# Two-layer mixing block with attention branches and a product-key expert layer

A Trainium2 kernel in Tile, and a series of changes to it. Each change is traced through the code, then its result is given.

The kernel runs one block on 256 tokens of width 2048: a pooling branch and sparse attention, then a memory cell and a second attention, then a product-key expert layer and a final norm. `stream` loads a weight block by DMA into a `wr` tile and splits it into a high tile `wh` and a low tile `wl`; `TensorE` multiplies high and low parts in three passes that accumulate in PSUM, and `VectorE` and `ScalarE` evacuate the sums. In the expert phase `route` and `g_quad` jobs are interleaved with `u_pair` matmuls, the results of `g_quad` and `u_pair` go through DRAM tiles, and `a_group` with `v_mm` accumulates the output in eight PSUM banks. No semaphore is written by hand: the scheduler orders reads and writes of each tile, and a tile waits for a free slot of its tag before its first write.

## The inputs

The reference program's inputs, by name, type and shape:

~~~text
x: float32 [1, 256, 2048]
norm_w: float32 [1, 2048]
w_in: float32 [1, 2048, 9264]
pool_mix: float32 [1, 4, 256, 256]
pool_scale: float32 [1, 1024]
cmp_pe_k: float32 [1, 32, 128]
cmp_w1_k: float32 [1, 32, 128, 256]
cmp_w2_k: float32 [1, 256, 128]
cmp_pe_v: float32 [1, 32, 128]
cmp_w1_v: float32 [1, 32, 128, 256]
cmp_w2_v: float32 [1, 256, 128]
w_pool_out: float32 [1, 1024, 2048]
w_nsa_out: float32 [1, 2048, 2048]
w_merge: float32 [1, 2048, 4096]
b_merge: float32 [1, 4096]
w_out: float32 [1, 2048, 2048]
final_norm_w: float32 [2048]
norm1_w_2: float32 [1, 2048]
w_in_2: float32 [1, 2048, 6160]
fox_f_bias_2: float32 [1, 8]
mlstm_conv_w_2: float32 [1, 4, 1024]
mlstm_conv_b_2: float32 [1, 1024]
mlstm_i_bias_2: float32 [1, 4]
mlstm_f_bias_2: float32 [1, 4]
fox_out_norm_w_2: float32 [1, 1024]
mlstm_out_norm_w_2: float32 [1, 1024]
w_out_2: float32 [1, 2048, 2048]
norm2_w_2: float32 [1, 2048]
peer_w_q_2: float32 [1, 2048, 2048]
peer_keys_2: float32 [1, 2, 128, 128]
peer_u_2: float32 [1, 16384, 2048]
peer_v_2: float32 [1, 16384, 2048]
final_norm_w_2: float32 [2048]
~~~

## The kernel

This version passes the check below. Parts that the changes do not touch are left out, as marked.

~~~python
from contextlib import ExitStack
import numpy as np
import concourse.bass as bass
import concourse.tile as tile
from concourse import mybir
F32 = mybir.dt.float32
F32R = mybir.dt.float32r
I32 = mybir.dt.int32
U32 = mybir.dt.uint32
AF = mybir.ActivationFunctionType
ALU = mybir.AluOpType
AX = mybir.AxisListType
P = 128
T = 256
D = 2048
KC = 16
EPS = 1e-6
NEG = -1e30
LOWEST = -3.4028234e38
DH_SCALE = 128 ** -0.5
MIX_ORDER = (0, 1, 2, 3, 8, 9, 10, 11, 4, 5, 6, 7, 12, 13, 14, 15)
def _t_blocks(w):
    k, n = w.shape
    a = w.reshape(k // 1024, 8, P, n // P, P)
    return np.ascontiguousarray(a.transpose(3, 0, 2, 1, 4)).reshape(n // P, k // 1024, P, 1024)
def _n_blocks(w):
    k, n = w.shape
    a = w.reshape(k // 256, 2, P, n // 512, 512)
    return np.ascontiguousarray(a.transpose(3, 0, 2, 1, 4)).reshape(n // 512, k // 256, P, 1024)
def _cols(v):
    return np.ascontiguousarray(v.reshape(-1, P).T)
def _prep(inp):
# ... lines 33 to 94 left out
    a["c_ccos"] = np.ascontiguousarray(np.tile(np.concatenate([cc, cc], 0), (1, 4)).astype(f32))
    a["c_csin"] = np.ascontiguousarray(np.tile(np.concatenate([-sc, sc], 0), (1, 4)).astype(f32))
# ... lines 97 to 107 left out
    a["c_iota"] = np.tile(np.arange(P, dtype=f32), (P, 1))
# ... lines 109 to 112 left out
def emit(tc, I, out):
    nc = tc.nc
    ve, se, te, dma = nc.vector, nc.scalar, nc.tensor, nc.sync.dma_start
    mult, add, sub, amax = ALU.mult, ALU.add, ALU.subtract, ALU.max
    es = ExitStack()
    def pool(stack, name, bufs=1, psum=False, **kw):
        if psum:
            kw["space"] = bass.MemoryType.PSUM
        return stack.enter_context(tc.tile_pool(name=name, bufs=bufs, **kw))
    cp = pool(es, "const")
    ws = pool(es, "stream")
    pad = ws.tile([P, 16], F32, name="pad")
    nc.gpsimd.memset(pad, 0.0)
    def const(key, pl=None):
        ap = I[key]
        t = (pl or cp).tile(list(ap.shape), F32, name="k_" + key)
        dma(t, ap)
        return t
    def ahead(mark, extra=800):
        return tc.high_priority(tc.cur_priority - mark + extra)
    def split(src, hi, lo, eng=None):
        se.activation(hi, src, AF.Copy)
        (eng or ve).tensor_tensor(lo, src, hi.bitcast(F32), op=sub)
    def split_scaled(src, scale, hi, lo):
        se.activation(hi, src, AF.Copy, scale=scale)
        ve.scalar_tensor_tensor(lo, src, scale, hi.bitcast(F32), op0=mult, op1=sub)
    NRAW, NHL = 4, 3
    on_pool = [0, 1, 0]
    more, turn = [], [0, 0]
    def raw_tile():
        turn[0] += 1
        if more and turn[0] % 2:
            return more[0].tile([P, 1024], F32, tag="wr", bufs=more[1], name="wr")
        return ws.tile([P, 1024], F32, tag="wr", bufs=NRAW, name="wr")
    def stream(src):
        n = src.shape[-1]
        r = raw_tile()
        dma(r[:, :n], src)
        turn[1] += 1
        pl, nb = (more[0], more[2]) if more and turn[1] % 5 in (1, 3) else (ws, NHL)
        h = pl.tile([P, 1024], F32R, tag="wh", bufs=nb, name="wh")
        l = pl.tile([P, 1024], F32R, tag="wl", bufs=nb, name="wl")
        on_pool[2] += 1
        eng = nc.gpsimd if on_pool[2] % on_pool[1] < on_pool[0] else ve
        split(r[:, :n], h[:, :n], l[:, :n], eng)
        return h, l
    def mm3(out_, ah, al, bh, bl, start, stop):
        te.matmul(out_, ah, bh, start=start, stop=False, skip_group_check=True)
        te.matmul(out_, ah, bl, start=False, stop=False, skip_group_check=True)
        te.matmul(out_, al, bh, start=False, stop=stop, skip_group_check=True)
    mm_pool = []
    def mmtile(name="mm"):
        return mm_pool[0].tile([P, 512], F32, tag="mm", bufs=mm_pool[1], name=name)
    first, between = [], []
    def dense_half(pt, w, n, hf, x, start, stop):
        h, l = first.pop() if first else stream(w[n, hf])
        for i in range(3):
            for k in range(8):
                kk, s = hf * 8 + k, slice(k * P, k * P + P)
                te.matmul(pt, (l if i == 2 else h)[:, s], x.lo(kk) if i == 1 else x.hi(kk),
                          start=start and i == 0 and k == 0, stop=stop and i == 2 and k == 7, skip_group_check=True)
        if between:
            f, c = between.pop(0)
            f(c)
    def pair_P(w, n2, x, nh=2):
        pt = mmtile()
        for a in range(2):
            for hf in range(nh):
                dense_half(pt[:, T * a:T * a + T], w, 2 * n2 + a, hf, x, hf == 0, hf == nh - 1)
        return pt.rearrange("p (a t) -> p a t", a=2)
    def pair_T(dst, w, n2, x, r=None, nh=2):
        pt = pair_P(w, n2, x, nh)
        if r is None:
            se.activation(dst, pt, AF.Copy)
        else:
            ve.tensor_tensor(dst, pt, two(r), op=mult)
        return dst
    def dense_N(w, n, x):
        pts = [mmtile("mmn") for _ in range(2)]
        for c in range(8):
            h, l = stream(w[n, c])
            for k in range(2):
                kk, s = c * 2 + k, slice(k * 512, k * 512 + 512)
                for tt in range(2):
                    ts = slice(tt * P, tt * P + P)
                    mm3(pts[tt], x.hi(kk)[:, ts], x.lo(kk)[:, ts], h[:, s], l[:, s], kk == 0, kk == 15)
        return pts
    def two(r):
        return r[:, None, :].to_broadcast([r.shape[0], 2, T])
    sy = pool(es, "sy")
    pad2 = sy.tile([P, 16], F32, name="pad2")
    nc.gpsimd.memset(pad2, 0.0)
    es_x = ExitStack()
    sx = pool(es_x, "sx")
    SW = 4160
    def big(i, dt):
        pl = sy if i in (0, 2, 3) else sx
        return pl.tile([P, SW], dt, tag=f"S{i}", name=f"S{i}")
    def act3(t, n=KC):
        return t[:, :n * T].rearrange("p (k t) -> p k t", k=n)
    class Parts:
        def __init__(self, *tiles):
            self.t = [t[:, :16 * T].rearrange("p (k i t) -> p k i t", k=8, i=2) for t in tiles]
        def both(self, kk):
            return self.t[kk // 8][:, kk % 8].rearrange("p i t -> p (i t)")
        def part(self, kk, i):
            if isinstance(kk, int):
                return self.t[kk // 8][:, kk % 8, i]
            a = kk.start // 8
            return self.t[a][:, kk.start - 8 * a:kk.stop - 8 * a, i]
        def hi(self, kk):
            return self.part(kk, 0)
        def lo(self, kk):
            return self.part(kk, 1)
    def parts(*slots):
        return Parts(*(big(i, F32R) for i in slots))
    es_a = ExitStack()
    pa = pool(es_a, "pa")
    mm_pool[:] = pool(es_a, "psm", psum=True), 3
    psa = pool(es_a, "psa", psum=True)
    def aux(i, name):
        return psa.tile([P, 512], F32, tag=f"x{i}", bufs=1, name=name)
# ... lines 235 to 248 left out
    kr0 = pa.tile([P, 2, T], F32, tag="rraw", bufs=2, name="kr0")
# ... lines 250 to 252 left out
    def rstd_of(dst, ss, scale):
# ... lines 254 to 257 left out
        v, y = (cp.tile([P, T], F32, tag=f"rs{i}", bufs=1, name=f"rs{i}")[:, :c] for i in range(2))
# ... lines 259 to 265 left out
    def sum_rows(pt, acc):
        for a in range(2):
            te.matmul(pt[:, :T], ones, acc[:, a], start=a == 0, stop=a == 1)
        return pt[:, :T]
    def per_token(r, pl, pt, name):
        rn = pl.tile([P, 2], F32, name=name)
        for tt in range(2):
            te.transpose(pt[:, P * tt:P * tt + P], r[:, P * tt:P * tt + P], ident)
        ve.tensor_copy(rn, pt[:, :T].rearrange("p (a c) -> p a c", a=2)[:, :, 0])
        return rn
    r0 = pa.tile([P, T], F32, name="r0")
    acc = pa.tile([P, 2, T], F32, tag="rraw", bufs=2, name="acc0")
    for c in range(8):
        sq = acc if c == 0 else pa.tile([P, 2, T], F32, tag="rsw", bufs=2, name="sq0")
# ... lines 280 to 282 left out
    rstd_of(r0, sum_rows(aux(0, "ss0"), acc), 1.0 / D)
    r0n = per_token(r0, pa, aux(1, "r0T"), "r0n")
    cosT, sinT = const("c_cos", pa), const("c_sin", pa)
    ve.tensor_tensor(cosT, cosT, r0, op=mult)
    ve.tensor_tensor(sinT, sinT, r0, op=mult)
    cmask, cok = const("c_cmask", pa), const("c_cok", pa)
    mask = const("c_mask")
    kv_h, kv_l = big(4, F32R), big(5, F32R)
# ... lines 291 to 293 left out
    for t in kcT:
        nc.gpsimd.memset(t.bitcast(F32), 0.0)
    def rope_pair(w, n2, dst_hi, dst_lo, shape=None):
        raw = pair_T(pa.tile([P, 2, T], F32, tag="rraw", bufs=2, name="rraw"), w, n2, xn)
        sw = pa.tile([P, 2, T], F32, tag="rsw", bufs=2, name="rsw")
        dma(sw[0:64], raw[64:128])
        dma(sw[64:128], raw[0:64])
        ve.tensor_tensor(raw, raw, two(cosT), op=mult)
        ve.tensor_tensor(sw, sw, two(sinT), op=mult)
        ve.tensor_tensor(raw, raw, sw, op=add)
        split(raw if shape is None else shape(raw), dst_hi, dst_lo)
    vcN = [pa.tile([16, 4, P], F32R, name=f"vcN{i}") for i in range(2)]
    es_p = ExitStack()
    pp = pool(es_p, "pp")
    es_c = ExitStack()
    pc = pool(es_c, "pc")
    pe = {s: const("pe_" + s, pc) for s in "kv"}
    w2 = {s: const("w2_" + s, pc) for s in "kv"}
    ccos, csin = const("c_ccos", pc), const("c_csin", pc)
    icnt = const("c_icnt", pp)
    pscale = const("pool_scale", pp)
    kb_h, kb_l = big(2, F32R), big(3, F32R)
    kbs = {s: [t[:, 1920 * i:1920 * i + 1920].rearrange("p (l c) -> p l c", l=32) for t in (kb_h, kb_l)]
           for i, s in enumerate("kv")}
    def cmp_blocks(s):
        kr = pc.tile([P, 4, T], F32, tag="kr", bufs=1, name="kr")
        for n2 in range(2):
            d = kr[:, 2 * n2:2 * n2 + 2]
            if (s, n2) == ("k", 0):
                ve.tensor_tensor(d, kr0, two(r0), op=mult)
            else:
                pair_T(d, I[f"w_{s}cr"], n2, xn, r0)
        kb = pc.tile([P, 32, 60], F32, tag="kb", bufs=1, name="kb")
        for j in range(4):
            for a in range(2):
                src = kr[:, j].rearrange("p (c b) -> p b c", b=16)[:, :, a:a + 15]
                ve.tensor_tensor(kb[:, 16 * a:16 * a + 16, 15 * j:15 * j + 15], src,
                                 pe[s][:, 16 * a:16 * a + 16, None].to_broadcast([P, 16, 15]), op=add)
        split(kb, kbs[s][0], kbs[s][1])
    def cmp_start(s):
        pt = aux(0, "cmp")
        def part(c):
            h, l = stream(I["w1_" + s][c])
            for i in range(4):
                ll, sl = 4 * c + i, slice(i * 256, i * 256 + 256)
                mm3(pt[:60, :256], kbs[s][0][:, ll], kbs[s][1][:, ll], h[:, sl], l[:, sl], ll == 0, ll == 31)
        between.extend((part, c) for c in range(8))
        return pt
    def cmp_hidden(pt):
        while between:
            f, c = between.pop(0)
            f(c)
        hd = pc.tile([60, 256], F32, tag="hd", bufs=2, name="hd")
        se.activation(hd, pt[:60, :256], AF.Silu)
        return hd
    def cmp_out(s, hd):
# ... lines 350 to 352 left out
        hdT = pc.tile([P, 2, 60], F32, tag="hdT", bufs=2, name="hdT")
        ve.tensor_copy(hdT, pt2[:, :128].rearrange("p (f c) -> p f c", f=2)[:, :, :60])
        if s == "k":
# ... lines 356 to 358 left out
            raw = pc.tile([P, 60], F32, name="kcraw")
            ve.tensor_copy(raw, pt3[:, :60])
            sw = pc.tile([P, 60], F32, name="kcsw")
# ... lines 362 to 365 left out
            ve.tensor_tensor(raw, raw, sw, op=add)
            split(raw.rearrange("p (j n) -> p j n", j=4), kcT[0][:, :, 0:15], kcT[1][:, :, 0:15])
        else:
            pt3 = aux(1, "vcN")
            for j in range(4):
                for f in range(2):
                    te.matmul(pt3[:15, P * j:P * j + P], hdT[:, f, 15 * j:15 * j + 15], w2[s][:, f],
                              start=f == 0, stop=f == 1, skip_group_check=True)
            for t in vcN:
                nc.gpsimd.memset(t.bitcast(F32), 0.0)
            split(pt3[:15].rearrange("p (j n) -> p j n", j=4), vcN[0][:15], vcN[1][:15])
    yp = sx.tile([P, 8, T], F32, tag="S6", name="yp")
    mixs = []
    def pool_group(g):
        u = [pp.tile([P, 2, 16 + T], F32, tag=f"u{i}", bufs=1, name=f"u{i}") for i in range(3)]
        for t in u:
            nc.gpsimd.memset(t[:, :, 0:16], 0.0)
        pair_T(u[0][:, :, 16:], I["w_up"], g, xn, r0)
        cur = u[0]
# ... lines 385 to 389 left out
        m = pp.tile([P, 2, T], F32, tag="pm", bufs=1, name="pm")
        ve.tensor_tensor(m, cur[:, :, 16:], icnt[:, g:g + 1].to_broadcast([P, 2, T]), op=mult)
        ve.tensor_tensor(m, m, u[0][:, :, 16:], op=sub)
        mh = pp.tile([P, 2, T], F32R, tag="pmh", bufs=1, name="pmh")
        ml = pp.tile([P, 2, T], F32R, tag="pml", bufs=1, name="pml")
        split(m, mh, ml)
        gp = pp.tile([P, 2, T], F32, tag="gp", bufs=1, name="gp")
        pair_T(gp, I["w_gp"], g, xn, r0)
        se.activation(gp, gp, AF.Silu)
        if g % 2 == 0:
            mixs[:] = stream(I["mix"][g // 2])
        ptz = psa.tile([P, 512], F32, tag="s", bufs=2, name="mixz")
        for dh in range(2):
            for ct in range(2):
                s = slice((g % 2) * 512 + ct * 256 + dh * P, (g % 2) * 512 + ct * 256 + dh * P + P)
                mm3(ptz[:, T * dh:T * dh + T], mixs[0][:, s], mixs[1][:, s], mh[:, ct], ml[:, ct], ct == 0, ct == 1)
        for dh in range(2):
            ve.scalar_tensor_tensor(yp[:, 2 * g + dh], ptz[:, T * dh:T * dh + T], pscale[:, 2 * g + dh:2 * g + dh + 1],
                                    gp[:, dh], op0=mult, op1=mult)
    def keys_pair(b, w, n2):
        o = [t[:, 2 * n2:2 * n2 + 2, 16:].rearrange("p j (a b c) -> p j a b c", a=2, b=2)[:, :, :, b] for t in kT]
        rope_pair(I[w], n2, o[0], o[1], lambda r: r.rearrange("p j (a c) -> p j a c", a=2))
    def values(b, w):
        for tt, pt in enumerate(dense_N(I[w], 0, xn)):
            split_scaled(pt, r0n[:, tt:tt + 1], vN[0][:, tt, b], vN[1][:, tt, b])
# ... lines 415 to 431 left out
    ptg = aux(0, "gb")
    h, l = stream(I["w_gb"])
    for k in range(KC):
        s = slice(48 * k, 48 * k + 48)
        mm3(ptg[:48, :T], h[:, s], l[:, s], xn.hi(k), xn.lo(k), k == 0, k == KC - 1)
    gbT = pp.tile([48, T], F32, tag="pm", bufs=1, name="gbT")
# ... lines 438 to 441 left out
    gates = pa.tile([P, 2, 48], F32, name="gates")
# ... lines 443 to 453 left out
    def q_pair(n2):
        rope_pair(I["w_q"], n2, qring[:, n2 % 4, 0], qring[:, n2 % 4, 1])
    def gn_pair(n2):
        v = og[:, 2 * n2:2 * n2 + 2]
        pair_T(v, I["w_gn"], n2, xn, r0)
        t = pq.tile([P, 2, T], F32, tag="th", bufs=1, name="th")
        se.activation(t, v, AF.Tanh, scale=0.5)
        ve.scalar_tensor_tensor(v, t, 1.0, v, op0=add, op1=mult)
    def nsa_unit(j, qt):
        nb = qt + 1
        mx = pq.tile([P, 12], F32, tag="mx", bufs=2, name="mx")
        ls = pq.tile([P, 12], F32, tag="ls", bufs=2, name="ls")
        sc = pq.tile([P, 4, 16], F32, tag="sc", bufs=2, name="sc")
# ... lines 467 to 471 left out
        if qt:
            cs = psa.tile([P, 64], F32, tag="c", bufs=1, name="cs")
# ... lines 474 to 477 left out
        for g in range(4):
            s = psa.tile([P, 512], F32, tag="s", bufs=2, name="s")
# ... lines 480 to 487 left out
            sm = pq.tile([P, 2, 2, P], F32, tag="sm", bufs=8, name="sm")
# ... lines 489 to 513 left out
        for i, (n, f, vh, vl) in enumerate(parts):
# ... lines 515 to 517 left out
            ph = pq.tile([P, 512], F32R, tag="ph", bufs=2, name="ph")
            pl = pq.tile([P, 512], F32R, tag="pl", bufs=2, name="pl")
            split(pt[:n], ph[:n], pl[:n])
            mm3(po, vh[:n], vl[:n], ph[:n], pl[:n], i == 0, i == len(parts) - 1)
        v = og[:, 4 * j:4 * j + 4, qt * P:qt * P + P]
        ve.scalar_tensor_tensor(v, po.rearrange("p (g c) -> p g c", g=4), 0.5, v, op0=mult, op1=mult)
    g0s, g1s = {}, {}
    def gate_pair(n2):
        for gs, off in ((g0s, 0), (g1s, 16)):
            g = gs[n2] = pg.tile([P, 2, T], F32, tag=f"g{off}", bufs=3, name=f"g{off}")
            pair_T(g, I["w_mg"], off // 2 + n2, xn, r0)
            for a in range(2):
                c = off + 2 * n2 + a
                se.activation(g[:, a], g[:, a], AF.Tanh, scale=0.5, bias=bmg[:, c:c + 1])
# ... lines 532 to 537 left out
    for j in range(4):
        mark = tc.cur_priority
        if j < 3:
            for n2 in range(2):
                q_pair(2 * j + 2 + n2)
            for n2 in range(2):
                gn_pair(2 * j + 2 + n2)
        else:
            for n2 in range(3):
                gate_pair(n2)
# ... lines 548 to 550 left out
    es_q.close()
    es_m = ExitStack()
    pm = pool(es_m, "pm")
    ypp = Parts(pm.tile([P, 16 * T + 16], F32R, name="ypp")[:, 16:])
    e8 = slice(0, 8)
    split(yp, ypp.hi(e8), ypp.lo(e8))
    on = parts(2, 4)
    for j in range(4):
        js = slice(4 * j, 4 * j + 4)
        split(og[:, js], on.hi(js), on.lo(js))
    mg = parts(5, 3)
    for n2 in range(8):
        g0, g1 = g0s[n2], g1s[n2]
        for g, w, x, nh in ((g0, "w_po", ypp, 1), (g1, "w_no", on, 2)):
            ve.scalar_tensor_tensor(g, g, 1.0, pair_P(I[w], n2, x, nh), op0=add, op1=mult)
        ve.tensor_tensor(g0, g0, g1, op=add)
        ns = slice(2 * n2, 2 * n2 + 2)
        split_scaled(g0, 0.5, mg.hi(ns), mg.lo(ns))
        if n2 < 5:
# ... lines 570 to 573 left out
    es_b = ExitStack()
    pb = pool(es_b, "pb")
    mm_pool[:] = pool(es_b, "psm2", psum=True), 3
    psa = pool(es_b, "psb", psum=True)
    def st(name):
        return psa.tile([P, 512], F32, tag="s", bufs=3, name=name)
    def nt(name):
        return psa.tile([P, 512], F32, tag="n", bufs=2, name=name)
    es_m = ExitStack()
    pm = pool(es_m, "pm2")
    fnw, n1w = const("fnw", pb), const("n1w", pb)
    fn1 = pb.tile([P, KC], F32, name="fn1")
# ... lines 586 to 591 left out
    acc1 = pm.tile([P, 2, T], F32, name="acc1")
    acc2 = pm.tile([P, 2, T], F32, name="acc2")
    for n2 in range(8):
        xs = x1[:, 2 * n2:2 * n2 + 2]
        ve.tensor_tensor(xs, pair_P(I["w_o"], n2, mg), xr[:, 2 * n2:2 * n2 + 2], op=add)
        s1 = acc1 if n2 == 0 else pm.tile([P, 2, T], F32, tag="s1", bufs=2, name="s1")
        s2_ = acc2 if n2 == 0 else pm.tile([P, 2, T], F32, tag="s2", bufs=2, name="s2")
# ... lines 599 to 608 left out
    r1 = pb.tile([P, T], F32, name="r1")
    rz = pb.tile([P, T], F32, name="rz")
# ... lines 611 to 617 left out
    rzh = pb.tile([P, 2], F32, name="rzh")
# ... lines 619 to 621 left out
    triu = pb.tile([P, T], F32R, name="triu")
    eyeR = pb.tile([P, P], F32R, name="eyeR")
    tmp = pc.tile([P, T], F32, tag="fsm", bufs=2, name="triu32")
# ... lines 625 to 629 left out
    gbias = pb.tile([P, 16], F32, name="gbias")
    dma(gbias, I["g_bias"].to_broadcast([P, 16]))
    gl = pb.tile([P, 2, 16], F32, name="gl")
    nlf = pb.tile([P, 2, 16], F32, name="nlf")
    nlh, nll, gih, gil = (pb.tile([P, 2, 16], F32R, name=n) for n in ("nlh", "nll", "gih", "gil"))
    def gate_logits():
# ... lines 636 to 640 left out
        gT = pb.tile([16, T], F32, name="gT")
# ... lines 642 to 650 left out
        t16 = pb.tile([P, 2, 16], F32, name="t16")
# ... lines 652 to 655 left out
    def bc(t, tt, c):
        return t[:, tt, c:c + 1].to_broadcast([P, P])
# ... lines 658 to 663 left out
    cell = sx.tile([P, 2, 4, 256], F32, tag="S6", name="cell")
    rden = pb.tile([P, 2, 4], F32, name="rden")
    def mem_values(nb):
        for tt, pt in enumerate(dense_N(I["z_mv"], nb, zn)):
            split_scaled(pt.rearrange("p (h c) -> p h c", h=2), rzn[:, tt:tt + 1],
                         va[0][:, tt, 2 * nb:2 * nb + 2, :256], va[1][:, tt, 2 * nb:2 * nb + 2, :256])
    def conv_pair(n2):
        xp = c_t[:, 3072:3072 + 520].rearrange("p (a t) -> p a t", a=2)
        nc.gpsimd.memset(xp[:, :, 0:4], 0.0)
        pair_T(xp[:, :, 4:], I["z_qk"], n2, zn, rz)
        for a in range(2):
            c = 2 * n2 + a
            y = qkc[:, c]
            ve.tensor_scalar(y, xp[:, a, 1:1 + T], convw[:, c, 0:1], convb[:, c:c + 1], op0=mult, op1=add)
            for j in range(1, 4):
                ve.scalar_tensor_tensor(y, xp[:, a, 1 + j:1 + j + T], convw[:, c, j:j + 1], y, op0=mult, op1=add)
    def mem_cell():
# ... lines 681 to 693 left out
        nb_ = pc.tile([P, 2, 2, 4], F32, name="nb_")
        ve.tensor_copy(nb_, pt[:, :16].rearrange("p (x c h) -> p x c h", x=2, c=2))
        nbt, nbl = nb_[:, 0], nb_[:, 1]
        mu = pc.tile([P, 2, 4], F32, name="mu")
        nmu = pc.tile([P, 2, 4], F32, name="nmu")
        mprev = pc.tile([P, 4], F32, name="mprev")
# ... lines 700 to 717 left out
        thr = pc.tile([P, 2, 4], F32, name="thr")
        ve.tensor_tensor(thr, nbt, mu, op=sub)
        se.activation(thr, thr, AF.Exp)
        inter = pc.tile([P, 4], F32, name="inter")
        ve.tensor_tensor(inter, mprev, mu[:, 1], op=sub)
        se.activation(inter, inter, AF.Exp)
        aw = pc.tile([P, 4], F32, name="aw")
# ... lines 725 to 728 left out
        den = pc.tile([P, 2, 4], F32, name="den")
        for hd in range(4):
            ptk = st("kN")
            te.transpose(ptk[:, :P], qkc[:, 4 + hd, :P], ident)
            kn = pc.tile([P, P], F32, tag="kn", bufs=1, name="kn")
            ve.tensor_scalar(kn, ptk[:, :P], aw[:, hd:hd + 1], None, op0=mult)
            knh = pc.tile([P, P], F32R, tag="knh", bufs=1, name="knh")
            knl = pc.tile([P, P], F32R, tag="knl", bufs=1, name="knl")
# ... lines 737 to 739 left out
            ch = pc.tile([P, 258], F32R, tag="ch", bufs=1, name="ch")
            cl = pc.tile([P, 258], F32R, tag="cl", bufs=1, name="cl")
            split(ptc[:, :258], ch, cl)
            for c in range(2):
# ... lines 744 to 749 left out
                sh = pc.tile([P, P], F32R, tag="sh", bufs=2, name="sh")
                sl = pc.tile([P, P], F32R, tag="sl", bufs=2, name="sl")
# ... lines 752 to 770 left out
    fo = pb.tile([P, 2, 8, P], F32, name="fo")
    lsum = pb.tile([P, 2, 8], F32, name="lsum")
    fss = pb.tile([P, 2, 8], F32, name="fss")
    css = pb.tile([P, 2, 4], F32, name="css")
    fv, fqk = {}, {}
    def fox_values(nb):
        fv[nb] = [pc.tile([P, 2, 512], F32R, tag=f"fv{i}", bufs=1, name=f"fv{i}") for i in range(2)]
        for tt, pt in enumerate(dense_N(I["z_fv"], nb, zn)):
            split_scaled(pt, rzn[:, tt:tt + 1], fv[nb][0][:, tt], fv[nb][1][:, tt])
    def fox_qk(n2):
        fqk[n2] = [pc.tile([P, 2, T], F32R, tag=f"fqk{i}", bufs=2, name=f"fqk{i}") for i in range(4)]
        for i, w, scale in ((0, "z_fq", DH_SCALE), (2, "z_fk", None)):
            t = pair_T(pc.tile([P, 2, T], F32, tag="fqt", bufs=1, name="fqt"), I[w], n2, zn, rz)
            if scale:
                split_scaled(t, scale, fqk[n2][i], fqk[n2][i + 1])
            else:
                split(t, fqk[n2][i], fqk[n2][i + 1])
    def fox_pair(n2):
        qh, ql, kh, kl = fqk[n2]
        fvh, fvl = fv[n2 // 2]
        for g in range(2):
            hd = 2 * n2 + g
            vs = slice(P * (hd % 4), P * (hd % 4) + P)
            for qt in range(2):
# ... lines 795 to 805 left out
                sm = pc.tile([P, T], F32, tag="fsm", bufs=2, name="fsm")
                mx = pc.tile([P, 1], F32, tag="fmx", bufs=3, name="fmx")
# ... lines 808 to 813 left out
                ph = pc.tile([P, T], F32R, tag="fph", bufs=2, name="fph")
                pl = pc.tile([P, T], F32R, tag="fpl", bufs=2, name="fpl")
# ... lines 816 to 821 left out
                sq = pc.tile([P, P], F32, tag="kn", bufs=1, name="fsq")
                se.activation(sq, po[:, :P], AF.Square, accum_out=fss[:, qt, hd:hd + 1])
    def fox_norm(h0, h1):
        n = h1 - h0
        v, r, t = (pc.tile([P, 2, n], F32, tag=f"fn{n}{i}", bufs=1, name="fn") for i in range(3))
        ve.reciprocal(v, lsum[:, :, h0:h1])
        ve.tensor_tensor(r, fss[:, :, h0:h1], v, op=mult)
        ve.tensor_tensor(r, r, v, op=mult)
        rstd_of(t, r, 1.0 / P)
        ve.tensor_tensor(fss[:, :, h0:h1], t, v, op=mult)
    def cell_norm(h0, h1):
        n = h1 - h0
        v, t = (pc.tile([P, 2, n], F32, tag=f"cn{n}{i}", bufs=1, name="cn") for i in range(2))
        ve.tensor_copy(v, css[:, :, h0:h1])
        rstd_of(t, v, 1.0 / 256)
        ve.tensor_copy(css[:, :, h0:h1], t)
    def out_gate(nb):
        for tt, pt in enumerate(dense_N(I["z_mo"], nb, zn)):
            sg = pc.tile([P, 2, 256], F32, tag="sg", bufs=1, name="sg")
            se.activation(sg, pt.rearrange("p (h c) -> p h c", h=2), AF.Tanh, scale=rzh[:, tt:tt + 1])
            for g in range(2):
                hd = 2 * nb + g
                co = cell[:, tt, hd]
                ve.scalar_tensor_tensor(co, sg[:, g], 1.0, co, op0=add, op1=mult)
                se.activation(sg[:, g], co, AF.Square, accum_out=css[:, tt, hd:hd + 1])
# ... lines 847 to 867 left out
    def mixed(kk, tile=nt):
        pt, at = tile("mxT"), MIX_ORDER.index(kk)
        for tt in range(2):
            if kk < 8:
                src, f = fo[:, tt, kk], fss[:, tt, kk:kk + 1]
            else:
                hd = (kk - 8) // 2
                src, f = cell[:, tt, hd, P * (kk % 2):P * (kk % 2) + P], css[:, tt, hd:hd + 1]
            ve.tensor_scalar(src, src, f, None, op0=mult)
            te.transpose(pt[:, P * tt:P * tt + P], src, ident)
        split_scaled(pt[:, :T], mixw[:, kk:kk + 1], mx_.hi(at), mx_.lo(at))
# ... lines 879 to 904 left out
    acc3 = pc.tile([P, 2, T], F32, name="acc3")
    vs_ = {}
    yacc = big(2, F32)[:, :2 * D].rearrange("p (a c) -> p a c", a=2)
    def to_rows(n2):
        pt = nt("x2N")
        for tt in range(2):
            for a in range(2):
                te.transpose(pt[:, T * tt + P * a:T * tt + P * a + P], x1[:, 2 * n2 + a, P * tt:P * tt + P], ident)
        se.activation(yacc[:, :, T * n2:T * n2 + T], pt.rearrange("p (a c) -> p a c", a=2), AF.Copy)
    def out_half(c, hf):
        if hf == 0:
            vs_[c] = mmtile()[:, :T]
        dense_half(vs_[c], I["w_o2"], c, hf, mx_, hf == 0, hf == 1)
    for c in range(3):
        out_half(c, 0)
    for n2 in range(8):
# ... lines 921 to 928 left out
        s1 = acc3 if n2 == 0 else pc.tile([P, 2, T], F32, tag="s1", bufs=2, name="s1")
# ... lines 930 to 934 left out
    es_qp = ExitStack()
    pqp = pool(es_qp, "pqp", side="right")
    qps = [pair_T(pqp.tile([P, 2, T], F32, name="qp0"), I["w_pq"], 0, x2)]
    for n2 in range(6, 8):
        to_rows(n2)
    r3 = cp.tile([P, T], F32, name="r3")
    rstd_of(r3, sum_rows(st("ss3"), acc3), 1.0 / D)
    x2s = parts(0, 3)
    for kk in range(KC):
        t = pc.tile([P, T], F32, tag="xs", bufs=3, name="xs")
        ve.scalar_tensor_tensor(t, x1[:, kk], n2w[:, kk:kk + 1], r3, op0=mult, op1=mult)
        split(t, x2s.hi(kk), x2s.lo(kk))
    qps.append(pair_T(pqp.tile([P, 2, T], F32, name="qp1"), I["w_pq"], 1, x2))
    for qp in qps:
# ... lines 949 to 951 left out
    es_x.close()
    es_e = ExitStack()
    bt = dict(reuse_waits="tile")
    pe_ = pool(es_e, "pe", **bt)
    psv = pool(es_e, "psv", psum=True, **bt)
    pd = pool(es_e, "pd", space=bass.MemoryType.DRAM)
    GRP = 8
    NG = P // GRP
    gdram = pd.tile([P, 16, P, 16], F32, name="gdram")
    udram = pd.tile([P, P, T], F32, name="udram")
    more[:] = [pool(es_e, "stream2", **bt), 4, 2]
    def bank(b, name):
        return psv.tile([P, 512], F32, tag=f"b{b}", bufs=1, name=name)
    keys = const("keysT", pe_)
    kyh = pe_.tile([P, 2, P], F32R, name="kyh")
    kyl = pe_.tile([P, 2, P], F32R, name="kyl")
    split(keys, kyh, kyl)
    iota = const("c_iota", pe_)
    iT, jT, gT_ = (pe_.tile([P, T], F32, name=n) for n in ("iT", "jT", "gT_"))
    gTh, gTl = (pe_.tile([P, T], F32R, name=n) for n in ("gTh", "gTl"))
    es_r = ExitStack()
    pr_ = pool(es_r, "pr", **bt)
    NH = 8
    st = pr_.tile([P, 2, NH, 2, 16], F32, name="st")
    it = pr_.tile([P, 2, NH, 2, 16], F32, name="it")
    sf = pr_.tile([P, 2, NH, 16], F32, name="sf")
    gi = pr_.tile([P, 2, NH, 16], F32, name="gi")
    gj = pr_.tile([P, 2, NH, 16], F32, name="gj")
    jobs, credit = [], [0.0]
    def work(us):
        credit[0] += us
        while jobs and credit[0] >= jobs[0][0]:
            c, f = jobs.pop(0)
            credit[0] -= c
            f()
    def dense_pair(pt, w, n2, rate):
        for a in range(2):
            for hf in range(2):
                dense_half(pt[:, T * a:T * a + T], w, 2 * n2 + a, hf, x2s, hf == 0, hf == 1)
                work(rate)
    def top16(src, vals, idx):
        ve.max(vals[:, 0:8], src)
        ve.max_index(idx[:, 0:8], vals[:, 0:8], src)
        ve.match_replace(src, vals[:, 0:8], src, LOWEST)
        ve.max(vals[:, 8:16], src)
        ve.max_index(idx[:, 8:16], vals[:, 8:16], src)
    nbank = [0]
    def side_bank(name):
        nbank[0] += 1
        return bank(4 + nbank[0] % 4, name)
    def route(hd, qp):
        qph = pr_.tile([P, 2, T], F32R, tag="qph", bufs=2, name="qph")
        qpl = pr_.tile([P, 2, T], F32R, tag="qpl", bufs=2, name="qpl")
        jobs.append((0.7, lambda: split(qp, qph, qpl)))
        def steps(tt):
            ts = slice(tt * P, tt * P + P)
            t = {}
            def scores():
                ps = side_bank("sc").rearrange("p (a n) -> p a n", a=4)
                for a in range(2):
                    mm3(ps[:, a], qph[:, a, ts], qpl[:, a, ts], kyh[:, a], kyl[:, a], True, True)
                t["sc"] = pr_.tile([P, 2, P], F32, tag="sc", bufs=3, name="sc")
                t["ix"] = pr_.tile([P, 2, 16], U32, tag="ix", bufs=2, name="ix")
                se.activation(t["sc"], ps[:, :2], AF.Copy)
            def pairs():
                ve.tensor_copy(it[:, tt, hd], t["ix"])
                t["cand"] = pr_.tile([P, 16, 16], F32, tag="cand", bufs=2, name="cand")
                ve.tensor_tensor(t["cand"], st[:, tt, hd, 0, :, None].to_broadcast([P, 16, 16]),
                                 st[:, tt, hd, 1:2, :].to_broadcast([P, 16, 16]), op=add)
            def best():
                t["px"] = pr_.tile([P, 16], U32, tag="px", bufs=2, name="px")
                top16(t["cand"].rearrange("p a b -> p (a b)"), sf[:, tt, hd], t["px"])
            def places():
                pi = pr_.tile([P, 2, 16], U32, tag="pi", bufs=2, name="pi")
                ve.tensor_scalar(pi[:, 0], t["px"], 4, None, op0=ALU.logical_shift_right)
                ve.tensor_scalar(pi[:, 1], t["px"], 15, None, op0=ALU.bitwise_and)
                t["pf"] = pr_.tile([P, 2, 16], F32, tag="pf", bufs=2, name="pf")
                ve.tensor_copy(t["pf"], pi)
            def key_of(a, dst):
                o1 = pr_.tile([P, 16, 16], F32, tag="oh", bufs=2, name="oh")
                ve.tensor_tensor(o1, iota[:, None, 0:16].to_broadcast([P, 16, 16]),
                                 t["pf"][:, a, :, None].to_broadcast([P, 16, 16]), op=ALU.is_equal)
                ve.tensor_tensor(o1, o1, it[:, tt, hd, a:a + 1, :].to_broadcast([P, 16, 16]), op=mult)
                ve.tensor_reduce(dst[:, tt, hd], o1, AX.X, add)
            jobs.append((0.1, scores))
            for a in range(2):
                jobs.append((1.4, lambda a=a: top16(t["sc"][:, a], st[:, tt, hd, a], t["ix"][:, a])))
            jobs.append((0.9, pairs))
            jobs.append((2.1, best))
            jobs.append((0.8, places))
            jobs.append((1.4, lambda: key_of(0, gi)))
            jobs.append((1.4, lambda: key_of(1, gj)))
        for tt in range(2):
            steps(tt)
    def gates():
        smax = pr_.tile([P, 2, NH], F32, name="smax")
        gsum = pr_.tile([P, 2, NH], F32, name="gsum")
# ... lines 1049 to 1057 left out
        for src, dst in ((gi, iT), (gj, jT), (sf, gT_)):
# ... lines 1059 to 1061 left out
            se.activation(dst, pt[:, :T], AF.Copy)
        split(gT_, gTh, gTl)
        es_r.close()
        es_qp.close()
        pv.append(pool(es_v, "pv", **bt))
    es_v = ExitStack()
    pv, gst = [], []
    def g_quad(t4):
        if t4 % 4 == 0:
            gst[:] = [pv[0].tile([P, P, 16], F32, tag="g", bufs=3, name="gst")]
        it4 = iota[:, None, :].to_broadcast([P, 4, P])
        def each(v, t, n):
            return v[:, t:t + n, None].to_broadcast([P, n, P])
        def quad(dt, tag, bufs):
            return pv[0].tile([P, 2, T], dt, tag=tag, bufs=bufs, name=tag).rearrange("p a (b c) -> p (a b) c", b=2)
        oi, oj = quad(F32, "gm", 2), quad(F32R, "ah", GRP // 2 + 1)
        ve.tensor_tensor(oi, it4, each(iT, 4 * t4, 4), op=ALU.is_equal)
        ve.tensor_tensor(oj, it4, each(jT, 4 * t4, 4), op=ALU.is_equal)
        for d in range(2):
            om = pv[0].tile([P, 2, T], F32R, tag="al", bufs=GRP // 2 + 1, name="om")
            pt = side_bank("G").rearrange("p (t i c) -> p t i c", t=2, i=2)
            tk, o2 = 4 * t4 + 2 * d, oi[:, 2 * d:2 * d + 2]
            for i, gt in enumerate((gTh, gTl)):
                for t in range(2):
                    se.activation(om[:, t, P * i:P * i + P], o2[:, t], AF.Copy, scale=gt.bitcast(F32)[:, tk + t:tk + t + 1])
            for t in range(2):
                te.matmul(pt[:, t].rearrange("p i c -> p (i c)"), oj[:, 2 * d + t], om[:, t], start=True, stop=True,
                          skip_group_check=True)
            c = 4 * (t4 % 4) + 2 * d
            g2 = gst[0][:, :, c:c + 2].rearrange("p i t -> p t i")
            se.activation(g2, pt[:, :, 0], AF.Copy)
            ve.tensor_tensor(g2, g2, pt[:, :, 1], op=add)
        if t4 % 4 == 3:
            dma(gdram[:, t4 // 4], gst[0])
    def u_pair(n2, rate):
        pt = bank(n2 % 3, "mm")
        dense_pair(pt, I["peer_u"], n2, rate)
        r = pe_.tile([P, 2, T], F32, tag="act", bufs=3, name="act")
        se.activation(r, pt.rearrange("p (a t) -> p a t", a=2), AF.Gelu)
        dma(udram[:, 2 * n2:2 * n2 + 2], r)
    on_pool[:2] = 0, 1
    RATE = 1.42
    nu = 0
    for hd in range(NH):
        if hd > 1:
            pt = bank(3, "qp")
            dense_pair(pt, I["w_pq"], hd, RATE)
            qp = pr_.tile([P, 2, T], F32, tag="qp", bufs=2, name="qp")
            se.activation(qp, pt.rearrange("p (a t) -> p a t", a=2), AF.Copy)
        else:
            qp = qps[hd]
        route(hd, qp)
        if hd:
            for _ in range(3):
                u_pair(nu, RATE)
                nu += 1
    jobs.append((6.0, gates))
    for t4 in range(64):
        jobs.append((2.6, lambda t4=t4: g_quad(t4)))
    while nu < P // 2:
        if nu == P // 2 - 2:
            work(1000.0)
        u_pair(nu, RATE)
        nu += 1
    pv = pv[0]
    def a_group(g):
        gt = pv.tile([P, 16, GRP, 16], F32, tag="g", bufs=3, name="gt")
        dma(gt, gdram[:, :, g * GRP:g * GRP + GRP, :])
        ut = pv.tile([P, GRP, T], F32, tag="u", bufs=2, name="ut")
        dma(ut, udram[:, g * GRP:g * GRP + GRP, :])
        res = []
        for k2 in range(GRP // 2):
            ah = pv.tile([P, 2, T], F32R, tag="ah", bufs=GRP // 2 + 1, name="ah")
            al = pv.tile([P, 2, T], F32R, tag="al", bufs=GRP // 2 + 1, name="al")
            m = pv.tile([P, 2, T], F32, tag="gm", bufs=2, name="gm")
            for a in range(2):
                v = ut[:, 2 * k2 + a].rearrange("p (a b) -> p a b", a=16)
                ve.tensor_tensor(m[:, a].rearrange("p (a b) -> p a b", a=16), v, gt[:, :, 2 * k2 + a], op=mult)
            split(m, ah, al)
            res += [(ah[:, a], al[:, a]) for a in range(2)]
        return res
    yb = {}
    def v_mm(i, a, c, w, tts=(0, 1)):
        f = dict(skip_group_check=True)
        for tt in tts:
            ts = slice(tt * P, tt * P + P)
            for p in range(2):
                for d in range(2):
                    te.matmul(yb[tt, c + d], a[p][:, ts], w[0][d], start=i == 0 and p == 0, stop=False, **f)
        for tt in tts:
            ts = slice(tt * P, tt * P + P)
            for d in range(2):
                te.matmul(yb[tt, c + d], a[0][:, ts], w[1][d], start=False, stop=i == P - 1, **f)
    def halves(t):
        return [t[:, 512 * c:512 * c + 512] for c in range(2)]
    LAST = 4
    fs = pe_.tile([P, 2, 4], F32, name="fs")
    ft = pe_.tile([P, 2], F32, name="ft")
    order = [(tt, 2 * dh + c) for dh in range(2) for tt in range(2) for c in range(2)]
    banks = [4, 5, 6, 7, 3, 0, 1, 2]
    for g in range(NG):
        ahl = a_group(g)
        for k in range(GRP - (LAST if g == NG - 1 else 0)):
            for dh in range(2):
                h, l = stream(I["peer_v"][g * GRP + k, dh])
                if g == 0 and k == 0:
                    for tt, c in order[4 * dh:4 * dh + 4]:
                        yb[tt, c] = bank(banks[4 * dh + 2 * tt + c % 2], "y")
                v_mm(g * GRP + k, ahl[k], 2 * dh, (halves(h), halves(l)))
    fw = pv.tile([P, D], F32, tag="g", bufs=3, name="fw")
    dma(fw, I["fnw2"].to_broadcast([P, D]))
    wl = []
    for k in range(GRP - LAST, GRP):
        for dh in range(2):
            src = I["peer_v"][(NG - 1) * GRP + k, dh]
            if k < GRP - 2:
                r = raw_tile()
                dma(r, src)
                if dh == 0:
                    big_ = big((0, 3)[k % 2], F32R)
                p = [big_[:, 2048 * dh + 1024 * i:2048 * dh + 1024 * i + 1024] for i in range(2)]
                split(r, p[0], p[1])
            else:
                p = stream(src)
            wl.append((k, dh, [halves(t) for t in p]))
    def last_norm(tt):
        f = ft[:, tt:tt + 1]
        ve.tensor_reduce(f, fs[:, tt], AX.X, add)
        rstd_of(f, f, 1.0 / D)
        o = pv.tile([P, D], F32, tag="g", bufs=3, name="o")
        for c in (2, 0, 3, 1):
            sl = slice(512 * c, 512 * c + 512)
            if c < 2:
                se.activation(o[:, sl], yacc[:, tt, sl], AF.Copy, scale=f)
            else:
                ve.scalar_tensor_tensor(o[:, sl], yacc[:, tt, sl], f, fw[:, sl], op0=mult, op1=mult)
            dma(out[0, tt * P:tt * P + P, sl], o[:, sl])
    for tt in range(2):
        for dh in range(2) if tt else (None,):
            for k, d, w in wl:
                if dh is None or dh == d:
                    v_mm((NG - 1) * GRP + k, ahl[k], 2 * d, w, (tt,))
            for c in range(4) if dh is None else range(2 * dh, 2 * dh + 2):
                s = slice(512 * c, 512 * c + 512)
                ve.tensor_tensor(yacc[:, tt, s], yacc[:, tt, s], yb[tt, c], op=add)
                sq = pv.tile([P, 2, T], F32, tag="gm", bufs=2, name="sq").rearrange("p a t -> p (a t)")
# ... lines 1208 to 1214 left out
_OUTS = [((1, T, D), "float32")]
def kernel(**inputs):
    import concourse.bacc as _bacc
    from concourse.bass_utils import run_bass_kernel_spmd as _run
    nc = _bacc.Bacc("TRN2", target_bir_lowering=False, num_devices=1)
    arrays = {f"in_{k}": v for k, v in _prep({k: np.asarray(v) for k, v in inputs.items()}).items()}
    aps = {k[3:]: nc.dram_tensor(k, a.shape, F32, kind="ExternalInput").ap() for k, a in arrays.items()}
    out = nc.dram_tensor("out_0_dram", (1, T, D), F32, kind="ExternalOutput").ap()
    with tile.TileContext(nc, schedule_with_timeline_sim=True) as tc:
        emit(tc, aps, out)
    r = _run(nc, [arrays], core_ids=[0])
    return r.results[0]["out_0_dram"]
~~~

## The check

Each version is built for the chip and then run in the instruction-level simulator with its race detector on. The run must end, and the outputs must be finite and agree with the reference within bounds. A version can fail by a data race (a PSUM bank conflict among them), a semaphore race, a deadlock, NaN or inf, wrong values, a read of memory that it has not written, or a refusal by the build. The simulator fills memory that was never written with NaN and refuses most reads of bytes that still belong to an earlier tile. Tile gives a tile its slot at its first write; tiles of one tag take their slots in the order in which the code first writes them, while other ready work may be reordered; a deadlock over slots is found when the kernel is built.

## Change 1, to the kernel above

~~~diff
--- before.py
+++ after.py
@@ -200,7 +200,7 @@
     def two(r):
         return r[:, None, :].to_broadcast([r.shape[0], 2, T])
     sy = pool(es, "sy")
-    pad2 = sy.tile([P, 16], F32, name="pad2")
+    pad2 = sy.tile([P, 48], F32, name="pad2")
     nc.gpsimd.memset(pad2, 0.0)
     es_x = ExitStack()
     sx = pool(es_x, "sx")
@@ -1066,19 +1066,21 @@
         pv.append(pool(es_v, "pv", **bt))
     es_v = ExitStack()
     pv, gst = [], []
+    def low_part(pl, name, at):
+        t = pl.tile([P, 2 * T + 64], F32R, tag="al", bufs=GRP // 2 + 1, name=name)
+        return t[:, at:at + 2 * T].rearrange("p (a t) -> p a t", a=2)
     def g_quad(t4):
         if t4 % 4 == 0:
             gst[:] = [pv[0].tile([P, P, 16], F32, tag="g", bufs=3, name="gst")]
         it4 = iota[:, None, :].to_broadcast([P, 4, P])
         def each(v, t, n):
             return v[:, t:t + n, None].to_broadcast([P, n, P])
-        def quad(dt, tag, bufs):
-            return pv[0].tile([P, 2, T], dt, tag=tag, bufs=bufs, name=tag).rearrange("p a (b c) -> p (a b) c", b=2)
-        oi, oj = quad(F32, "gm", 2), quad(F32R, "ah", GRP // 2 + 1)
+        oi = pv[0].tile([P, 2, T], F32, tag="gm", bufs=2, name="oi").rearrange("p a (b c) -> p (a b) c", b=2)
+        oj = pv[0].tile([P, 2, T], F32R, tag="ah", bufs=GRP // 2 + 1, name="oj").rearrange("p a (b c) -> p (a b) c", b=2)
         ve.tensor_tensor(oi, it4, each(iT, 4 * t4, 4), op=ALU.is_equal)
         ve.tensor_tensor(oj, it4, each(jT, 4 * t4, 4), op=ALU.is_equal)
         for d in range(2):
-            om = pv[0].tile([P, 2, T], F32R, tag="al", bufs=GRP // 2 + 1, name="om")
+            om = low_part(pv[0], "om", 48)
             pt = side_bank("G").rearrange("p (t i c) -> p t i c", t=2, i=2)
             tk, o2 = 4 * t4 + 2 * d, oi[:, 2 * d:2 * d + 2]
             for i, gt in enumerate((gTh, gTl)):
~~~

The change widens `pad2` to 48 columns, adds `low_part`, which makes a wider tile of tag `al` and returns a 512-column view, and uses it for `om` at offset 48. Two things are to be checked: whether slots of tag `al` serve both the wider `om` and the unchanged `al` of `a_group`, and whether every pool still fits in SBUF with the added columns.

`low_part` makes tiles of 2 * T + 64 = 576 columns under tag `al` with `bufs=GRP // 2 + 1` = 5. The `al` of `a_group` keeps 512 columns with the same tag, pool and `bufs`. A tag's slots take the size of its largest tile, so each of the five is 2,304 bytes per partition. The view of `om` covers columns 48 to 559; its four `se.activation` calls write 128 columns each, which are all 512 that the two matmuls read. `split(m, ah, al)` writes all 512 columns of `al`. Both users fit the slot, and neither reads a column it did not write.

`pv` grows by 5 * 256 = 1,280 bytes to 66,816, and `pad2` by 128. While `pv` is open, the tiles with printed sizes take 41,024 bytes in `stream`, 50,112 in `sy`, 14,912 in `pe_`, 32,768 in `stream2` and 3,072 in `const`; `es_x`, `es_r` and `es_qp` are closed by then. The sum is 208,704 bytes, or 203.8 KiB, and the Trainium skill's page "SBUF — State Buffer" gives about 208 KiB as usable, which leaves some 4 KiB for `mask` and the constants left out. Earlier phases gain only the 128 bytes of `pad2`.

Verdict: it passes the check.

Result: the version passed the check.

## Change 2, to the kernel above

~~~diff
--- before.py
+++ after.py
@@ -401,7 +401,7 @@
         ptz = psa.tile([P, 512], F32, tag="s", bufs=2, name="mixz")
         for dh in range(2):
             for ct in range(2):
-                s = slice((g % 2) * 512 + ct * 256 + dh * P, (g % 2) * 512 + ct * 256 + dh * P + P)
+                s = slice(ct * 256 + dh * P, ct * 256 + dh * P + P)
                 mm3(ptz[:, T * dh:T * dh + T], mixs[0][:, s], mixs[1][:, s], mh[:, ct], ml[:, ct], ct == 0, ct == 1)
         for dh in range(2):
             ve.scalar_tensor_tensor(yp[:, 2 * g + dh], ptz[:, T * dh:T * dh + T], pscale[:, 2 * g + dh:2 * g + dh + 1],
~~~

The change drops the term `(g % 2) * 512` from the slice `s` with which `pool_group` reads `mixs`. Two things are to be checked: whether `s` selects the weights of group `g` for both parities of `g`, and whether the tiles in `mixs`, streamed when `g % 2 == 0`, still hold their data when the following group reads them.

`mixs` is loaded from `I["mix"][g // 2]`, one block of 1024 columns for two groups. In the kernel above, `(g % 2) * 512` sends even groups to columns 0 to 511 and odd groups to columns 512 to 1023. The rest of the slice, `ct * 256 + dh * P` with `ct` and `dh` in 0 and 1, spans only 0 to 511. Without the term, groups 1 and 3 multiply their own `mh` and `ml` by the weights of groups 0 and 2. Their `ptz` is wrong, and with it `yp[:, 2 * g + dh]` for chunks 2, 3, 6 and 7 of the eight.

An odd group calls no `stream` for `mix`, so it reads the tiles that the even group left in `mixs`. Those tiles keep their slots until their last reader, and the odd group's `mm3` calls are readers. `stream` wrote all 1024 columns, so every column read holds valid data; this place holds, and the numbers stay finite.

Nothing later corrects `yp`: `split(yp, ypp.hi(e8), ypp.lo(e8))` passes it to the `w_po` product, then to `mg` and `w_o`. Half of the pooling branch is wrong in the output.

Verdict: it gives wrong values.

Result: the version gave wrong values.

~~~text
output 0 (1, 256, 2048): relative error 6.639e-01 (under 2e-2 is asked for); farthest at (0, 162, 1256): 18.4691219329834 for -12.025315284729004
~~~

## Change 3, to the kernel above

~~~diff
--- before.py
+++ after.py
@@ -136,25 +136,22 @@
     def split_scaled(src, scale, hi, lo):
         se.activation(hi, src, AF.Copy, scale=scale)
         ve.scalar_tensor_tensor(lo, src, scale, hi.bitcast(F32), op0=mult, op1=sub)
-    NRAW, NHL = 4, 3
-    on_pool = [0, 1, 0]
-    more, turn = [], [0, 0]
+    far = pool(es, "far", side="right")
+    raws, heads, rests, turn = [(ws, 4)], [(ws, 3)], [(ws, 2), (far, 1)], [0, 0, 0]
+    def rotate(i, pools, dt, tag):
+        seq = [p for p in pools for _ in range(p[1])]
+        pl, nb = seq[turn[i] % len(seq)]
+        turn[i] += 1
+        return pl.tile([P, 1024], dt, tag=tag, bufs=nb, name=tag)
     def raw_tile():
-        turn[0] += 1
-        if more and turn[0] % 2:
-            return more[0].tile([P, 1024], F32, tag="wr", bufs=more[1], name="wr")
-        return ws.tile([P, 1024], F32, tag="wr", bufs=NRAW, name="wr")
+        return rotate(0, raws, F32, "wr")
     def stream(src):
         n = src.shape[-1]
         r = raw_tile()
         dma(r[:, :n], src)
-        turn[1] += 1
-        pl, nb = (more[0], more[2]) if more and turn[1] % 5 in (1, 3) else (ws, NHL)
-        h = pl.tile([P, 1024], F32R, tag="wh", bufs=nb, name="wh")
-        l = pl.tile([P, 1024], F32R, tag="wl", bufs=nb, name="wl")
-        on_pool[2] += 1
-        eng = nc.gpsimd if on_pool[2] % on_pool[1] < on_pool[0] else ve
-        split(r[:, :n], h[:, :n], l[:, :n], eng)
+        h = rotate(1, heads, F32R, "wh")
+        l = rotate(2, rests, F32R, "wl")
+        split(r[:, :n], h[:, :n], l[:, :n])
         return h, l
     def mm3(out_, ah, al, bh, bl, start, stop):
         te.matmul(out_, ah, bh, start=start, stop=False, skip_group_check=True)
@@ -396,12 +393,11 @@
         gp = pp.tile([P, 2, T], F32, tag="gp", bufs=1, name="gp")
         pair_T(gp, I["w_gp"], g, xn, r0)
         se.activation(gp, gp, AF.Silu)
-        if g % 2 == 0:
-            mixs[:] = stream(I["mix"][g // 2])
+        mixs[:] = stream(I["mix"][g // 2][:, 512 * (g % 2):512 * (g % 2) + 512])
         ptz = psa.tile([P, 512], F32, tag="s", bufs=2, name="mixz")
         for dh in range(2):
             for ct in range(2):
-                s = slice((g % 2) * 512 + ct * 256 + dh * P, (g % 2) * 512 + ct * 256 + dh * P + P)
+                s = slice(ct * 256 + dh * P, ct * 256 + dh * P + P)
                 mm3(ptz[:, T * dh:T * dh + T], mixs[0][:, s], mixs[1][:, s], mh[:, ct], ml[:, ct], ct == 0, ct == 1)
         for dh in range(2):
             ve.scalar_tensor_tensor(yp[:, 2 * g + dh], ptz[:, T * dh:T * dh + T], pscale[:, 2 * g + dh:2 * g + dh + 1],
@@ -959,7 +955,11 @@
     NG = P // GRP
     gdram = pd.tile([P, 16, P, 16], F32, name="gdram")
     udram = pd.tile([P, P, T], F32, name="udram")
-    more[:] = [pool(es_e, "stream2", **bt), 4, 2]
+    near = pool(es_e, "near", **bt)
+    ws2 = pool(es_e, "stream2", **bt)
+    raws.append((ws2, 4))
+    heads.append((ws2, 2))
+    rests.insert(1, (ws2, 2))
     def bank(b, name):
         return psv.tile([P, 512], F32, tag=f"b{b}", bufs=1, name=name)
     keys = const("keysT", pe_)
@@ -1072,13 +1072,13 @@
         it4 = iota[:, None, :].to_broadcast([P, 4, P])
         def each(v, t, n):
             return v[:, t:t + n, None].to_broadcast([P, n, P])
-        def quad(dt, tag, bufs):
-            return pv[0].tile([P, 2, T], dt, tag=tag, bufs=bufs, name=tag).rearrange("p a (b c) -> p (a b) c", b=2)
-        oi, oj = quad(F32, "gm", 2), quad(F32R, "ah", GRP // 2 + 1)
+        def quad(pl, dt, tag, bufs):
+            return pl.tile([P, 2, T], dt, tag=tag, bufs=bufs, name=tag).rearrange("p a (b c) -> p (a b) c", b=2)
+        oi, oj = quad(pv[0], F32, "gm", 2), quad(near, F32R, "ah", GRP // 2 + 1)
         ve.tensor_tensor(oi, it4, each(iT, 4 * t4, 4), op=ALU.is_equal)
         ve.tensor_tensor(oj, it4, each(jT, 4 * t4, 4), op=ALU.is_equal)
         for d in range(2):
-            om = pv[0].tile([P, 2, T], F32R, tag="al", bufs=GRP // 2 + 1, name="om")
+            om = near.tile([P, 2, T], F32R, tag="al", bufs=GRP // 2 + 1, name="om")
             pt = side_bank("G").rearrange("p (t i c) -> p t i c", t=2, i=2)
             tk, o2 = 4 * t4 + 2 * d, oi[:, 2 * d:2 * d + 2]
             for i, gt in enumerate((gTh, gTl)):
@@ -1099,7 +1099,6 @@
         r = pe_.tile([P, 2, T], F32, tag="act", bufs=3, name="act")
         se.activation(r, pt.rearrange("p (a t) -> p a t", a=2), AF.Gelu)
         dma(udram[:, 2 * n2:2 * n2 + 2], r)
-    on_pool[:2] = 0, 1
     RATE = 1.42
     nu = 0
     for hd in range(NH):
@@ -1124,6 +1123,8 @@
         u_pair(nu, RATE)
         nu += 1
     pv = pv[0]
+    heads[1:] = []
+    rests[2:] = []
     def a_group(g):
         gt = pv.tile([P, 16, GRP, 16], F32, tag="g", bufs=3, name="gt")
         dma(gt, gdram[:, :, g * GRP:g * GRP + GRP, :])
@@ -1131,8 +1132,8 @@
         dma(ut, udram[:, g * GRP:g * GRP + GRP, :])
         res = []
         for k2 in range(GRP // 2):
-            ah = pv.tile([P, 2, T], F32R, tag="ah", bufs=GRP // 2 + 1, name="ah")
-            al = pv.tile([P, 2, T], F32R, tag="al", bufs=GRP // 2 + 1, name="al")
+            ah = near.tile([P, 2, T], F32R, tag="ah", bufs=GRP // 2 + 1, name="ah")
+            al = near.tile([P, 2, T], F32R, tag="al", bufs=GRP // 2 + 1, name="al")
             m = pv.tile([P, 2, T], F32, tag="gm", bufs=2, name="gm")
             for a in range(2):
                 v = ut[:, 2 * k2 + a].rearrange("p (a b) -> p a b", a=16)
~~~

The change rotates streamed tiles over pool lists, adds pools `far` and `near`, and has each `pool_group` stream its own 512 columns of `mix`. Two things are to be checked: whether the half streamed into `mixs` and the slice `s` name the same weights for every `g`, and whether the tiles kept in `wl` can all be written with the slots left in `heads` and `rests`.

`stream` takes `n = src.shape[-1]`, here 512, so it loads and splits columns `512 * (g % 2)` and up of `I["mix"][g // 2]` into columns 0 to 511 of its tiles. `s` covers `ct * 256 + dh * P`, 128 wide, which is 0 to 511. Tile column c is source column 512 * (g % 2) + c, exactly the one the former slice named. Only the same group reads `mixs`, and its `mm3` calls need only earlier streams, so even a `wl` in the one-slot `far` is released without a circle.

`wl` keeps four streams, k = 6 and 7 with both `dh`; k = 4 and 5 sit in `big_`. `rests[2:] = []` leaves 2 + 2 slots, enough for four consecutive turns. `heads[1:] = []` leaves three `wh` slots, so (7, 1) waits for an earlier one, such as (6, 0).

The readers of (6, 0) are its `v_mm` for `tt` 0 and 1, on `yb[tt, 0]` and `yb[tt, 1]`, after k = 4 and 5 in those banks. (7, 1) touches only `yb[tt, 2]` and `yb[tt, 3]`. Both readers are ready without it and may be scheduled ahead, so the slot comes free.

Verdict: it passes the check.

Result: the version passed the check.

## Change 4, on top of change 1

~~~diff
--- before.py
+++ after.py
@@ -121,7 +121,7 @@
         return stack.enter_context(tc.tile_pool(name=name, bufs=bufs, **kw))
     cp = pool(es, "const")
     ws = pool(es, "stream")
-    pad = ws.tile([P, 16], F32, name="pad")
+    pad = ws.tile([P, 48], F32, name="pad")
     nc.gpsimd.memset(pad, 0.0)
     def const(key, pl=None):
         ap = I[key]
@@ -302,7 +302,8 @@
         ve.tensor_tensor(sw, sw, two(sinT), op=mult)
         ve.tensor_tensor(raw, raw, sw, op=add)
         split(raw if shape is None else shape(raw), dst_hi, dst_lo)
-    vcN = [pa.tile([16, 4, P], F32R, name=f"vcN{i}") for i in range(2)]
+    vcN = [pa.tile([16, 4 * P + 16], F32R, name=f"vcN{i}")[:, 16 - 16 * i:528 - 16 * i].rearrange("p (j c) -> p j c", j=4)
+           for i in range(2)]
     es_p = ExitStack()
     pp = pool(es_p, "pp")
     es_c = ExitStack()
@@ -551,7 +552,7 @@
     es_q.close()
     es_m = ExitStack()
     pm = pool(es_m, "pm")
-    ypp = Parts(pm.tile([P, 16 * T + 16], F32R, name="ypp")[:, 16:])
+    ypp = Parts(pm.tile([P, 16 * T + 48], F32R, name="ypp")[:, 16:])
     e8 = slice(0, 8)
     split(yp, ypp.hi(e8), ypp.lo(e8))
     on = parts(2, 4)
@@ -1134,7 +1135,7 @@
         res = []
         for k2 in range(GRP // 2):
             ah = pv.tile([P, 2, T], F32R, tag="ah", bufs=GRP // 2 + 1, name="ah")
-            al = pv.tile([P, 2, T], F32R, tag="al", bufs=GRP // 2 + 1, name="al")
+            al = low_part(pv, "al", 0)
             m = pv.tile([P, 2, T], F32, tag="gm", bufs=2, name="gm")
             for a in range(2):
                 v = ut[:, 2 * k2 + a].rearrange("p (a b) -> p a b", a=16)
~~~

The change widens `pad`, `ypp` and the `vcN` tiles, takes `vcN` as offset views, and makes `al` in `a_group` through `low_part` at offset 0. Two things are to be checked: whether each `vcN` view stays inside its tile and is written wherever it is read, and whether `om` at offset 48 and `al` at offset 0 can follow each other in the slots of tag `al`.

Each `vcN` tile has 4 * P + 16 = 528 columns. The view `16 - 16 * i:528 - 16 * i` is columns 16 to 527 for i = 0 and 0 to 511 for i = 1; both are 512 wide, inside the tile, and split into four rows of 128. `nc.gpsimd.memset(t.bitcast(F32), 0.0)` runs over the view, so it zeroes all 16 partitions of those 512 columns, and `split` then overwrites the first 15. The list holds only the views, so the 16 columns outside each have no reader. Every element reachable through `vcN` is written.

`om` and `al` now both come from `low_part`: 576 columns, tag `al`, five slots of one size. `om` uses columns 48 to 559, `al` columns 0 to 511. A tile takes its slot at its first write, after the earlier tile's readers are done, so `al` follows an `om` whose matmuls have ended. `split(m, ah, al)` writes all 512 columns of the view, and `v_mm` reads only through `al[:, a]`. Columns 512 to 559, last written through `om`, are never read as `al`. A group keeps four `al` of five slots.

Verdict: it passes the check.

Result: the version passed the check.

## Change 5, on top of change 4

~~~diff
--- before.py
+++ after.py
@@ -121,7 +121,7 @@
         return stack.enter_context(tc.tile_pool(name=name, bufs=bufs, **kw))
     cp = pool(es, "const")
     ws = pool(es, "stream")
-    pad = ws.tile([P, 48], F32, name="pad")
+    pad = ws.tile([P, 16], F32, name="pad")
     nc.gpsimd.memset(pad, 0.0)
     def const(key, pl=None):
         ap = I[key]
@@ -313,8 +313,9 @@
     ccos, csin = const("c_ccos", pc), const("c_csin", pc)
     icnt = const("c_icnt", pp)
     pscale = const("pool_scale", pp)
+    pp.tile([P, 40], F32, name="pad3")
     kb_h, kb_l = big(2, F32R), big(3, F32R)
-    kbs = {s: [t[:, 1920 * i:1920 * i + 1920].rearrange("p (l c) -> p l c", l=32) for t in (kb_h, kb_l)]
+    kbs = {s: [t[:, 32 + 2048 * i:2080 + 2048 * i].rearrange("p (l c) -> p l c", l=32)[:, :, :60] for t in (kb_h, kb_l)]
            for i, s in enumerate("kv")}
     def cmp_blocks(s):
         kr = pc.tile([P, 4, T], F32, tag="kr", bufs=1, name="kr")
@@ -1076,8 +1077,9 @@
         it4 = iota[:, None, :].to_broadcast([P, 4, P])
         def each(v, t, n):
             return v[:, t:t + n, None].to_broadcast([P, n, P])
-        oi = pv[0].tile([P, 2, T], F32, tag="gm", bufs=2, name="oi").rearrange("p a (b c) -> p (a b) c", b=2)
-        oj = pv[0].tile([P, 2, T], F32R, tag="ah", bufs=GRP // 2 + 1, name="oj").rearrange("p a (b c) -> p (a b) c", b=2)
+        def quad(dt, tag, bufs):
+            return pv[0].tile([P, 2, T], dt, tag=tag, bufs=bufs, name=tag).rearrange("p a (b c) -> p (a b) c", b=2)
+        oi, oj = quad(F32, "gm", 2), quad(F32R, "ah", GRP // 2 + 1)
         ve.tensor_tensor(oi, it4, each(iT, 4 * t4, 4), op=ALU.is_equal)
         ve.tensor_tensor(oj, it4, each(jT, 4 * t4, 4), op=ALU.is_equal)
         for d in range(2):
~~~

The change narrows `pad`, declares a tile `pad3` that nothing writes, lays `kbs` out with 64 columns per row from column 32, and restores `quad`. Two things are to be checked: whether the `kbs` views stay within `SW` without overlap and every column that `cmp_start` reads is written, and whether the build and the slot allocation accept `pad3` without a write.

For `kbs`, i = 0 takes columns 32 to 2079 and i = 1 takes 2080 to 4127 of tiles `SW` = 4160 wide. The two ranges meet without overlap and end 32 columns short of the tile. Each is 32 rows of 64 columns, cut by `[:, :, :60]` to 60. `cmp_blocks` fills `kb`, [P, 32, 60], completely: `a` covers the two halves of 16 rows and `j` four runs of 15 columns. `split(kb, kbs[s][0], kbs[s][1])` then writes all 60 columns of every row. `cmp_start` reads `kbs[s][0][:, ll]` and `kbs[s][1][:, ll]` for `ll` 0 to 31, 60 columns each, and the four columns between rows are outside the view. No unwritten column is read.

`pp.tile([P, 40], F32, name="pad3")` keeps no reference, and no instruction names the tile. A slot is given at the first write, so `pad3` never asks for one and no other tile can wait on it. With no reader, no NaN can come from it. Its default tag is its own name, so it shares no slot with a live tile. The restored `quad` gives the same tags, shapes and `bufs` for `oi` and `oj`.

Verdict: it passes the check.

Result: the version passed the check.

## Change 6, on top of change 3

~~~diff
--- before.py
+++ after.py
@@ -397,7 +397,7 @@
         ptz = psa.tile([P, 512], F32, tag="s", bufs=2, name="mixz")
         for dh in range(2):
             for ct in range(2):
-                s = slice(ct * 256 + dh * P, ct * 256 + dh * P + P)
+                s = slice((g % 2) * 512 + ct * 256 + dh * P, (g % 2) * 512 + ct * 256 + dh * P + P)
                 mm3(ptz[:, T * dh:T * dh + T], mixs[0][:, s], mixs[1][:, s], mh[:, ct], ml[:, ct], ct == 0, ct == 1)
         for dh in range(2):
             ve.scalar_tensor_tensor(yp[:, 2 * g + dh], ptz[:, T * dh:T * dh + T], pscale[:, 2 * g + dh:2 * g + dh + 1],
~~~

The change adds the term `(g % 2) * 512` to the slice `s` with which `pool_group` reads `mixs`, leaving the `stream` call as it is. Two things are to be checked: whether every column that `s` selects was written by the `stream` call of the same group, and whether those columns hold the `mix` weights of group `g` for both parities.

The `stream` call gets `I["mix"][g // 2][:, 512 * (g % 2):512 * (g % 2) + 512]`, so `n` is 512. `dma(r[:, :n], src)` and `split(r[:, :n], h[:, :n], l[:, :n])` then write columns 0 to 511 of the 1024-column `wh` and `wl` tiles, for both parities of `g`. For g = 0 the slice `s` stays within 0 to 511. For g = 1 its first value, with `dh` and `ct` 0, is 512 to 639, and this tile has no write there.

The first reader is the first matmul of `mm3`, through `mixs[0][:, s]`, the `wh` tile. `heads` gives `wh` three slots, and the four halves of `I["w_gp"]` streamed before it in the same group were 1024 columns wide. The upper 512 columns of the slot therefore still belong to an earlier `wh` tile, and the simulator refuses the read. On a chip the product would use those leftover weights.

As for the weights, even groups find theirs in columns 0 to 511. Odd groups have theirs in the same columns, because the source slice already applied the offset; `s` applies it again and passes over them.

Verdict: it reads memory that it has not written, or goes out of bounds.

Result: the version read memory that it had not written, or went out of bounds.

~~~text
RuntimeError: Attempt to read data for sbuf tensor wh_1867 (id: 247) accessed memory that's potentially conflicting with
  - wh_1775 (line 145, 
~~~
